# A change to a kernel

A Trainium2 kernel in raw Bass. Each change is traced through the code before it is run; then its result is given, and at the end why.

## The inputs

From the reference program:

~~~python
D_MODEL = 2048
BATCH = 1
SEQ = 256
DEPTH = 1
HEAD_DIM = 128
N_HEADS_DIFF = 6
N_HEADS_MOBA = 4
N_HEADS_DIL = 6
N_SELF_HEADS = N_HEADS_DIFF + N_HEADS_MOBA + N_HEADS_DIL
W_DIFF = N_HEADS_DIFF * HEAD_DIM
W_MOBA = N_HEADS_MOBA * HEAD_DIM
W_DIL = N_HEADS_DIL * HEAD_DIM
MIX_WIDTH = W_DIFF + W_MOBA + W_DIL
DIFF_QK_DIM = HEAD_DIM // 2
Q_BLOCK = 128
MOBA_BLOCK = 256
MOBA_TOPK = 3
MOBA_Q_CHUNK = 64
DIL_PAIRS = ((128, 1), (512, 4), (2048, 16))
DIL_BLOCK = 128
N_BUCKETS = 32
REL_MAX_DIST = 2048
N_MEM = 256
N_MEM_HEADS = 4
MEM_WIDTH = N_MEM_HEADS * HEAD_DIM
D_FF = 5632
CONV_WIDTH = 3
NORM_EPS = 1e-6
NEG_INF = -1e30
MIX_WIDTH_2 = D_MODEL
NSA_HEADS = 8
NSA_KV_HEADS = 2
HEAD_DIM_2 = MIX_WIDTH_2 // 2 // NSA_HEADS
NSA_WIDTH = NSA_HEADS * HEAD_DIM_2
GQA_GROUP = NSA_HEADS // NSA_KV_HEADS
KV_WIDTH = NSA_KV_HEADS * HEAD_DIM_2
ROPE_DIM = HEAD_DIM_2 // 4
ROPE_THETA = 500000.0
CMP_LEN = 32
CMP_STRIDE = 16
CMP_HIDDEN = 2 * HEAD_DIM_2
SEL_LEN = 64
def setup_inputs(seed=0):
    out = dict(first_inputs(seed))
    for name, value in second_inputs(seed + 1).items():
        if name != "x":
            out[name + "_2"] = value
    return out
def setup_inputs(seed=0):
    import zlib
    import numpy as np
    out = dict(_drawn_inputs(seed))
    spreads = {}
    factors = {'g_mix': 2.874,
     'diff_subln': 4.049,
     'g_cross': 8.0,
     'g_mem': 8.0,
     'g_ffn': 3.803,
     'conv_b': 8.0,
     'ff1_pre_g_2': 4.503,
     'ff1_post_g_2': 6.37,
     'mix_pre_g_2': 3.498,
     'mix_post_g_2': 13.6,
     'cmp_pos_k_2': 8.0,
     'nsa_gate_b_2': 50.085,
     'conv_b_2': 3.144,
     'rg_b_a_2': 54.164,
     'rg_b_i_2': 40.398,
     'attn_out_g_2': 27.918,
     'rec_out_g_2': 27.885,
     'ff2_pre_g_2': 22.925,
     'ff2_post_g_2': 37.391,
     'ple_pre_g_2': 34.612,
     'ple_post_g_2': 25.516,
     'cmp_pos_v_2': 6.571}
    for name, (base, spread) in spreads.items():
        noise = np.random.default_rng([zlib.crc32(name.encode()), seed]).standard_normal(out[name].shape)
        drawn = base * np.exp(spread * noise) if base else spread * noise
        out[name] = __import__('jax').numpy.asarray(drawn.astype(out[name].dtype))
    for name, factor in factors.items():
        out[name] = (out[name] * factor).astype(out[name].dtype)
    return out
~~~

## The kernel

This version passes the check below. Parts that the changes do not touch are left out, as marked.

~~~python
import math
from contextlib import ExitStack
import numpy as np
import concourse.bass as bass
from concourse import mybir
F32 = mybir.dt.float32
F32R = mybir.dt.float32r
I32 = mybir.dt.int32
ALU = mybir.AluOpType
ACT = mybir.ActivationFunctionType
AX_X = mybir.AxisListType.X
P = 128
# ... lines 13 to 16 left out
FC = FF // P
# ... lines 18 to 38 left out
PHASES = [("w_in", 5, 8), ("w_in_b", 7, 8), ("w_out", 4, 8), ("w_ckv", 2, 8), ("w_cq", 1, 8), ("w_co", 4, 2),
          ("up", 22, 8), ("down", 4, 22), ("ff1_up", 22, 8), ("ff1_down", 4, 22),
          ("in_c", 1, 8), ("nsa", 9, 0), ("wo_a", 4, 4), ("wo_r", 4, 4),
          ("ff2_up", 22, 8), ("ff2_down", 4, 22), ("ple_gate", 4, 8), ("ple_proj", 4, 1)]
PH = {}
_u = _c = 0
for _name, _cbs, _upc in PHASES:
    PH[_name] = dict(name=_name, u0=_u, c0=_c, cbs=_cbs, upc=_upc)
# ... lines 47 to 144 left out
def program(nc, a, out):
    with ExitStack() as ctx:
# ... lines 147 to 165 left out
        HR = sb("HR", "h", [P, FC, 2, T], F32R)
# ... lines 167 to 171 left out
        S = sb("S", "s", [P, 2688])
# ... lines 173 to 177 left out
        acc = ctx.enter_context(nc.psum_tensor("acc", [P, 8, 512], F32))
# ... lines 179 to 183 left out
        t1_full, acc_free = sem("t1_full"), sem("acc_free")
# ... lines 185 to 227 left out
        def bank_of(g):
            return 4 * ((g + 1) % 2) if g < PH["in_c"]["c0"] else 4 * (g % 2)
        def t1_count(g):
            return g + 1 - (0 if g < 5 else 11 if g < 76 else 28)
        def stat_bank(ph):
            return (bank_of(ph["c0"]) + 4) % 8 + 3
# ... lines 234 to 242 left out
        NORMS = ["mix", "mem", "cross", "ffn", "final", "ff1_pre", "ff1_post", "mix_pre",
                 "attn", "rec", "mix_post", "ff2_pre", "ff2_post", "ple_pre", "ple_post"]
# ... lines 245 to 249 left out
        SRC = {n: 4 * i for i, n in enumerate(["ffn", "final", "ff1_pre", "mix_pre", "ff2_pre",
# ... lines 251 to 270 left out
        maps_of = [[m for m, (pp, _) in enumerate(maps) if pp == p] for p in range(16)]
# ... lines 272 to 305 left out
        T1R = sb("T1R", "t1", [P, 4, T], F32R)
        T2R = sb("T2R", "t2", [P, 4, T], F32R)
        XCH = [(T1R if c < 4 else T2R)[:, c % 4, :] for c in range(8)]
        XCL = [HR[:, c // 2, c % 2, :] for c in XC_LO]
        XC = HFc[:, OF + 8:OF + 16, :]
        LA = HFc[:, ZX:ZX + 8, :]
        IX = HF[:, CBR + 1616:CBR + 3664].rearrange("p (c t) -> p c t", t=T)
        A_ = OPF[:, 0:2048].rearrange("p (c t) -> p c t", t=T)
        SPC = [8, 16, 24, 32, 48]
        NSUM = [16, 40]
        block = ctx.enter_context(nc.Block())
        @block.sync
        def _(sp):
            def load_x(g):
                sp.dma_start(X[:, 4 * g:4 * g + 4, :], a["x"].rearrange("(c p) t -> p c t", p=P)[:, 4 * g:4 * g + 4, :])\
                  .then_inc(x_in[g], 16)
            def load(u, more, src):
                if u >= SLOTS:
                    sp.wait_ge(lo_done, more + (u - SLOTS + 1))
                s = u % SLOTS
                w = src.shape[-1]
                sp.dma_start(raw[:, s, :].rearrange("p (k n) -> p k n", n=w), src).then_inc(raw_full[s], 16)
            def stream(name, col, weight, rows=256, width=NB):
                ph = PH[name]
                def block(c, i):
                    for u in range(ph["upc"]):
                        w, first = weight(c), col(c, i)
                        if name == "w_in" and c == 0 and u < 4:
                            load_x(u)
                        src = w[u * rows:(u + 1) * rows, bass.ds(first, width)]
                        load(ph["u0"] + c * ph["upc"] + u, i * (2 * ph["upc"]),
                             src.rearrange("(k p) n -> p k n", p=P))
                run_blocks(sp, ph, block, peel=1 if name == "w_in" else 0)
            def plain(w, first=0):
                return (lambda c, i: i * (2 * NB) + (c * NB + first)), (lambda c: w)
            def pairs(g, u, first_u=0):
                return ((lambda c, i: i * NB + ((c // 2) * NB + (first_u if c % 2 else 0))),
                        (lambda c: u if c % 2 else g))
            stream("w_in", *plain(a["w_in"]))
            for s in range(56):
                cb, r = LATE_COLS[s // 8], s % 8
                load(PH["w_in_b"]["u0"] + s, 0,
                     a["w_in"][256 * r:256 * r + 256, NB * cb:NB * cb + NB].rearrange("(k p) n -> p k n", p=P))
            for s, (c, r) in enumerate(OUT_UNITS):
                load(PH["w_out"]["u0"] + s, 0,
                     a["w_out"][256 * r:256 * r + 256, NB * c:NB * c + NB].rearrange("(k p) n -> p k n", p=P))
            stream("w_ckv", *plain(a["w_ckv"]))
            stream("w_cq", *plain(a["w_cq"]))
            stream("w_co", *plain(a["w_co"]))
            stream("up", *pairs(a["w_up"], a["w_up"], FF))
            stream("down", *plain(a["w_down"]))
            stream("ff1_up", *pairs(a["ff1_w_gate_2"], a["ff1_w_up_2"]))
            stream("ff1_down", *plain(a["ff1_w_down_2"]))
            stream("in_c", *plain(a["w_in_2"], 1024))
            for s, unit in enumerate(STAGE):
                if unit[0] == "w":
                    _, _, col, u = unit
                    src = a["w_in_2"][256 * u:256 * u + 256, col:col + NB].rearrange("(k p) n -> p k n", p=P)
                elif unit[0] == "c":
                    src = a[("cmp_k_w1_2", "cmp_v_w1_2")[unit[1]]][512 * unit[2]:512 * unit[2] + 512, :]\
                        .rearrange("(l p) n -> p l n", p=P)
                elif unit[0] == "g":
                    src = a["w_in_2"][1024 * unit[1]:1024 * unit[1] + 1024, 2560:2560 + P].rearrange("(k p) n -> p k n", p=P)
                else:
                    src = a[("rg_w_a_2", "rg_w_i_2")[unit[1]]].rearrange("h i j -> i h j")
                load(PH["nsa"]["u0"] + s, 0, src)
            for name, row in (("wo_a", 0), ("wo_r", 1024)):
                for n in range(16):
                    c, u = n // 4, n % 4
                    load(PH[name]["u0"] + n, 0,
                         a["w_out_2"][row + 256 * u:row + 256 * u + 256, NB * c:NB * c + NB]
                         .rearrange("(k p) n -> p k n", p=P))
            stream("ff2_up", *pairs(a["ff2_w_gate_2"], a["ff2_w_up_2"]))
            stream("ff2_down", *plain(a["ff2_w_down_2"]))
            stream("ple_gate", *plain(a["w_ple_gate_2"]))
            stream("ple_proj", *plain(a["w_ple_proj_2"]))
            for g in range(4):
                sp.wait_ge(out_done, g + 1)
                sp.dma_start(out.rearrange("(c p) t -> p c t", p=P)[:, 4 * g:4 * g + 4, :],
                             X[:, 4 * g:4 * g + 4, :]).then_inc(out_stored, 16)
            sp.wait_ge(out_stored, 16 * 4)
        @block.tensor
        def _(pe):
            def stat(name, src, bank=7):
                pe.wait_ge(colsum_ready, N[name] + 1)
                pe.wait_ge(ones_set, 1)
# ... lines 392 to 397 stand in the diff
                chunks = 1024 // width
                def block(c, i):
                    g = ph["c0"] + c
                    if g == 1:
                        pe.wait_ge(rt_sb, 1)
                    if g >= 2:
                        pe.wait_ge(acc_free, i * 2 + (g - 1))
                    b = bank_of(g)
                    for u in range(ph["upc"]):
                        n = ph["u0"] + c * ph["upc"] + u
                        s = n % SLOTS
                        ready(u)
                        pe.wait_ge(lo_done, i * (2 * ph["upc"]) + (n + 1))
                        for k in range(chunks):
                            x = opr(chunks * u + k)
                            last = u == ph["upc"] - 1 and k == chunks - 1
                            first = u == 0 and k == 0
                            for t in range(tiles):
                                col = k * width + t * P
                                if t % 2 == 0 or first:
                                    pe.matmul(acc[:, b + t, :], wh[:, s, col:col + P], x,
                                              start=first, stop=False)
                                mm = pe.matmul(acc[:, b + t, 0:T], wl[:, s, col:col + P], x[:, 0, :],
                                               start=False, stop=last and t % 2 == 0)
                                if t % 2 == 1 and not first:
                                    mm = pe.matmul(acc[:, b + t, :], wh[:, s, col:col + P], x,
                                                   start=False, stop=last)
                        mm.then_inc(units_used, 1)
                    if norm and isinstance(i, int) and c == 0:
                        stat(norm, colsum, bank=stat_bank(ph))
                    if after:
                        after(c)
                run_blocks(pe, ph, block, peel=2 if after else 1 if norm else 0)
            def from_op(first, per_unit=2):
                return (lambda k: OPR[:, k, :, :]), (lambda u: pe.wait_ge(xs_lo, first + per_unit * (u + 1)))
            pe.wait_ge(tab_loaded, 48)
            pe.matmul(acc[0:16, 2, :], HF[0:32, 0:16], HF[0:32, 512:1024], start=True, stop=True).then_inc(rt_ps, 1)
            gemm("w_in", *from_op(XS["mix"]), norm="mix")
            pe.wait_ge(cst_loaded, 16)
            def unit(n, g, ks, first, last):
                s = n % SLOTS
                pe.wait_ge(lo_done, n + 1)
                for k in range(2):
                    for t in range(4):
                        col = k * NB + t * P
                        dst, w_hi, w_lo = shared_tile(g, t), wh[:, s, col:col + P], wl[:, s, col:col + P]
                        pe.matmul(dst, w_hi, ks[k][:, 0, :], start=first and k == 0 and t % 2 == 0, stop=False,
                                  skip_group_check=True)
                        pe.matmul(dst, w_hi, ks[k][:, 1, :], start=False, stop=False, skip_group_check=True)
                        mm = pe.matmul(dst, w_lo, ks[k][:, 0, :], start=False, stop=last and k == 1,
                                       skip_group_check=True)
                mm.then_inc(units_used, 1)
            def scores(p):
                h = HEADS[p]
                pe.wait_ge(a_q, p + 1)
                if p == 6:
                    pe.wait_ge(d_var, 3)
                for m in maps_of[p]:
                    if m >= 2:
                        pe.wait_ge(a_sb, m if p >= 6 else m - 1)
                    lo, hi = (64 * maps[m][1], 64 * maps[m][1] + 64) if h < 6 else (0, P)
                    q, k, b = Qrev[p % 2], HFc[:, KC[h], :], score_bank(m)
                    pe.matmul(acc[:, b, 0:256], q[lo:hi, 0:P], k[lo:hi, :], start=True, stop=True)
                    pe.matmul(acc[:, b, 256:384], q[lo:hi, P:T], k[lo:hi, 0:P],
                              start=True, stop=True).then_inc(a_s, 1)
                if 1 <= p < 6:
                    pe.wait_ge(a_pt, p)
                if p >= 1:
                    pe.wait_ge(v_nat, p)
                for kt in range(2):
                    mm = pe.transpose(turned_v(p)[:, kt * P:(kt + 1) * P],
                                      HFc[:, VC[h], kt * P:(kt + 1) * P], ident[:, :])
                mm.then_inc(v_tp, 1)
            def turn(p):
                pe.wait_ge(a_pn, p + 1)
                if p >= 1:
                    pe.wait_ge(a_pt, p)
                if p < 6:
                    pe.wait_ge(v_nat, p + 1)
                pe.transpose(acc[:, 6, 0:P], Pn[:, 0:P], ident[:, :])
# ... lines 478 to 489 left out
                          start=False, stop=True).then_inc(a_o, 1)
            def attention(step):
                p = place_of(step, lambda p: LAG[p] + 1)
                if p is not None:
                    values(p)
                p = place_of(step, lambda p: LAG[p])
                if p is not None:
                    turn(p)
                p = place_of(step, lambda p: 0)
                if p is not None:
                    scores(p)
                if step in (28, 31, 34):
                    j = (step - 28) // 3
                    pe.wait_ge(d_sq, j + 1)
                    pe.matmul(acc[:, 4 + j, :], ones[:, :], HF[:, DSQ + 512 * j:DSQ + 512 * (j + 1)],
                              start=True, stop=True).then_inc(d_ps, 1)
            for s in range(56):
                g, u = PH["w_in_b"]["c0"] + s // 8, s % 8
                if u == 0:
                    pe.wait_ge(acc_free, g - 1)
                unit(PH["w_in_b"]["u0"] + s, g, [OPR[:, 2 * u + k, :, :] for k in range(2)], u == 0, u == 7)
                attention(s)
            for s, (c, r) in enumerate(OUT_UNITS):
                g = PH["w_out"]["c0"] + c
                first, last = s in (0, 6, 16, 24), s in (13, 15, 23, 31)
                if first:
                    pe.wait_ge(acc_free, g - 1)
                pe.wait_ge(xs_lo, XS["attn1"] + (13 if r in (3, 4) else 9 if r >= 5 else 3))
                unit(PH["w_out"]["u0"] + s, g, [HR[:, OUT_AT[2 * r + k], :, :] for k in range(2)], first, last)
                attention(56 + s)
                if s == 25:
                    stat("mem", colsum)
            gemm("w_ckv", lambda k: OPR[:, k, :, :], lambda u: pe.wait_ge(xs_lo, XS["mem"] + 16))
            gemm("w_cq", lambda k: HR[:, k, :, :], lambda u: pe.wait_ge(xs_lo, XS["cross"] + 2 * (u + 1)))
            pe.wait_ge(acc_free, PH["w_cq"]["c0"])
            stat("cross", colsum, bank=stat_bank(PH["w_cq"]))
            pe.wait_ge(proj_out, 8)
            for n in range(2):
                for j in range(4):
                    h, kt = (4 * n + j) // 2, j % 2
                    mm = pe.transpose(acc[:, 6 + n, j * P:(j + 1) * P],
                                      HFc[:, MKV + 4 + h, kt * P:(kt + 1) * P], ident[:, :])
                mm.then_inc(m_vtp, 1)
            mv = HF[:, MV:MV + 1024].rearrange("p (h t d) -> p h t d", h=4, t=2)
            Pm = [S[:, 0:512], S[:, 512:1024]]
            PTm = [S[:, 1024:1536], S[:, 1536:2048]]
            def m_scores(h):
                if h >= 2:
                    pe.wait_ge(m_p, h - 1)
                for t in range(2):
                    mm = pe.matmul(acc[:, h % 2, t * T:(t + 1) * T], HFc[:, MQ + h, t * P:(t + 1) * P],
                                   HFc[:, MKV + h, :], start=True, stop=True)
                mm.then_inc(m_s, 1)
            def m_turn(h):
                pe.wait_ge(m_pn, h + 1)
                if h >= 2:
                    pe.wait_ge(m_pt, h - 1)
                for kt in range(2):
                    for t in range(2):
                        mm = pe.transpose(acc[:, 2 + h % 2, kt * T + t * P:kt * T + (t + 1) * P],
                                          Pm[h % 2][:, t * T + kt * P:t * T + (kt + 1) * P], ident[:, :])
                mm.then_inc(m_tp, 1)
            def m_values(h):
                pe.wait_ge(m_pt, h + 1)
                if h >= 2:
                    pe.wait_ge(xs_lo, XS["catt"] + h - 1)
                for kt in range(2):
                    mm = pe.matmul(acc[:, 4 + h % 2, 0:T], mv[:, h, kt, :], PTm[h % 2][:, kt * T:(kt + 1) * T],
                                   start=(kt == 0), stop=(kt == 1))
                mm.then_inc(m_o, 1)
            pe.wait_ge(m_vnat, 2)
            m_scores(0)
            for h in range(4):
                if h + 1 < 4:
                    m_scores(h + 1)
                m_turn(h)
                m_values(h)
            pe.wait_ge(xs_lo, XS["catt"] + 4)
            gemm("w_co", *from_op(XS["catt"]))
            def from_hidden(f):
# ... lines 570 to 579 stand in the diff
            vcn = HF[0:NCMP, NC + 30:NC + 286].rearrange("p (g d) -> p g d", g=2)
            vsw = HF[:, NV:NV + 1024].rearrange("p (b g t d) -> p b g t d", b=2, g=2, t=2)
            swap = HF[0:32, OF * T:OF * T + 32]
            def gate_unit(n, g, u):
                s = n % SLOTS
                pe.wait_ge(lo_done, n + 1)
                for k in range(8):
                    x, first, last = OPR[:, 8 * u + k, :, :], u == 0 and k == 0, u == 1 and k == 7
                    w_hi, w_lo, dst = wh[:, s, k * P:(k + 1) * P], wl[:, s, k * P:(k + 1) * P], shared_tile(g, 0)
                    pe.matmul(dst, w_hi, x[:, 0, :], start=first, stop=False, skip_group_check=True)
                    pe.matmul(dst, w_hi, x[:, 1, :], start=False, stop=False, skip_group_check=True)
                    mm = pe.matmul(dst, w_lo, x[:, 0, :], start=False, stop=last, skip_group_check=True)
                mm.then_inc(units_used, 1)
            def cmp_unit(n, c, u):
                s = n % SLOTS
                if u == 0:
                    pe.wait_ge(cb_lo, 2 - c)
                pe.wait_ge(lo_done, n + 1)
                for k in range(4):
                    l = 4 * u + k
                    bh = CBRT[:, 2 * c, l * 30:l * 30 + P]
                    bl = CBRT[:, 2 * c + 1, l * 30:l * 30 + P]
                    w_h, w_l = wh[:, s, k * T:(k + 1) * T], wl[:, s, k * T:(k + 1) * T]
                    pe.matmul(acc[:, 4 + c, 0:T], bh, w_h, start=(l == 0), stop=False)
                    pe.matmul(acc[:, 4 + c, 0:T], bl, w_h, start=False, stop=False)
                    mm = pe.matmul(acc[:, 4 + c, 0:T], bh, w_l, start=False, stop=(l == 31))
                mm.then_inc(units_used, 1)
            def gate_pairs(n, r):
                s = n % SLOTS
                pe.wait_ge(xc_lo, 8)
                pe.wait_ge(lo_done, n + 1)
                for j in range(4):
                    q = 4 * r + j
                    if q == 0:
                        pe.wait_ge(acc_free, g0 + 8)
                        pe.wait_ge(rope_rd, 7)
                    if q >= 3:
                        pe.wait_ge(r_sig, q - 2)
                    for t in range(2):
                        h = 2 * j + t
                        dst = acc[:, RG_BANKS[q], t * T:(t + 1) * T]
                        w_hi, w_lo = wh[:, s, h * P:(h + 1) * P], wl[:, s, h * P:(h + 1) * P]
                        pe.matmul(dst, w_hi, XCH[h], start=(t == 0), stop=False, skip_group_check=True)
                        pe.matmul(dst, w_hi, XCL[h], start=False, stop=False, skip_group_check=True)
                        mm = pe.matmul(dst, w_lo, XCH[h], start=False, stop=True, skip_group_check=True)
                    if j < 3:
                        mm.then_inc(r_ps, 1)
                mm.then_inc(units_used, 1)
            def n_scores(h):
                g = h // 4
                if h == 0:
                    pe.wait_ge(c_kv, 1)
                    pe.wait_ge(v_nat, 18)
                pe.wait_ge(rope_done, 5 if h < 4 else 6 if h < 6 else 7)
                if h >= 1:
                    pe.wait_ge(n_pt, h)
                q = HFc[:, h, :]
                for br, kc in ((0, 12 + g), (1, 16 + g)):
                    pe.matmul(acc[:, 4 + br, 0:P], q[:, 0:P], HFc[:, kc, 0:P], start=True, stop=True)
                    pe.matmul(acc[:, 4 + br, P:3 * P], q[:, P:T], HFc[:, kc, :], start=True, stop=True)
                for t in range(2):
                    mm = pe.matmul(acc[:, 4, 384 + NCMP * t:384 + NCMP * (t + 1)], q[:, t * P:(t + 1) * P],
                                   kTc[:, NCMP * g:NCMP * (g + 1)], start=True, stop=True)
                mm.then_inc(n_s, 1)
            def n_turn(h):
                pn = nsa_p[h % 2]
                pe.wait_ge(n_pn, h + 1)
                for br in range(2):
                    o = 416 * br
                    pe.transpose(acc[:, 4 + br, 0:P], pn[:, o:o + P], ident[:, :])
                    pe.transpose(acc[:, 4 + br, P:2 * P], pn[:, o + P:o + 2 * P], ident[:, :])
                    pe.transpose(acc[:, 4 + br, 2 * P:3 * P], pn[:, o + 2 * P:o + 3 * P], ident[:, :])
                for t in range(2):
                    mm = pe.transpose(acc[0:NCMP, 4 + t, 3 * P:4 * P],
                                      pn[:, 384 + NCMP * t:384 + NCMP * (t + 1)], ident[:, :])
                mm.then_inc(n_tp, 1)
            ptt = HF[:, NPT:NPT + 768].rearrange("p (b n) -> p b n", b=2)
            ptc = HF[0:NCMP, NPT + 768:NPT + 1024]
            def n_values(h):
                g = h // 4
# ... lines 660 to 669 left out
            def rope(step):
                if step in TURNS_OF_ROPE:
# ... lines 672 to 675 left out
                    else:
                        pe.wait_ge(acc_free, g0 + (0, 1, 1, 2, 3, 4, 4)[j])
# ... lines 678 to 688 left out
            def turn_values(b):
                if b == 0:
                    pe.wait_ge(rope_rd, 4)
                else:
                    pe.wait_ge(v_nat, 17)
                    pe.wait_ge(acc_free, g0 + 3)
                for j in range(4):
                    g, kt = j // 2, j % 2
                    mm = pe.transpose(acc[:, 7, j * P:(j + 1) * P],
                                      HFc[:, 14 + 4 * b + g, kt * P:(kt + 1) * P], ident[:, :])
                mm.then_inc(v_tp, 1)
            def compressed(step):
                if step == 47:
                    pe.wait_ge(v_nat, 18)
                    pe.wait_ge(c_gelu, 2)
                    for c in range(2):
                        for j in range(2):
                            mm = pe.transpose(acc[:, 7, (2 * c + j) * 30:(2 * c + j + 1) * 30],
                                              CHID[c][:, j * P:(j + 1) * P], ident[0:30, 0:30])
                    mm.then_inc(c_tp, 1)
                if step == 48:
                    pe.wait_ge(c_tps, 1)
                    pe.wait_ge(w2_loaded, 32)
                    for j in range(2):
                        pe.matmul(acc[:, 7, 0:30], W2[0][:, j * P:(j + 1) * P], CHIDT[:, 0, j, :],
                                  start=(j == 0), stop=(j == 1))
                    for g in range(2):
                        for j in range(2):
                            mm = pe.matmul(acc[0:NCMP, 7, P + g * P:P + (g + 1) * P],
                                           CHIDT[:, 1, j, NCMP * g:NCMP * (g + 1)],
                                           W2[1][:, j * P:(j + 1) * P], start=(j == 0), stop=(j == 1))
                    mm.then_inc(c_out, 1)
            for s, item in enumerate(STAGE):
                n = n0 + s
                if item[0] == "w":
                    _, e, _, u = item
                    first, last = u == (4 if e == 8 else 0), u == (3 if e == 8 else 7)
                    if first:
                        pe.wait_ge(acc_free, g0 + e - 1)
                    unit(n, g0 + e, [OPR[:, 2 * u + k, :, :] for k in range(2)], first, last)
                elif item[0] == "c":
                    cmp_unit(n, item[1], item[2])
                elif item[0] == "g":
                    if item[1] == 0:
                        pe.wait_ge(acc_free, g0 + 3)
                    gate_unit(n, g0 + 4, item[1])
                else:
                    gate_pairs(n, item[1])
                rope(s)
                if s in (25, 38):
                    turn_values((25, 38).index(s))
                compressed(s)
                if s == 50:
                    pe.wait_ge(c_kv, 1)
                    pe.wait_ge(gt_sig, 1)
                    for t in range(2):
                        mm = pe.transpose(acc[:, 7, 24 * t:24 * t + 24], HFc[0:24, ZG, t * P:(t + 1) * P],
                                          ident[0:24, 0:24])
                    mm.then_inc(gt_tp, 1)
                if s - 4 in NSTART:
                    n_values(NSTART.index(s - 4))
                if s - 3 in NSTART:
                    n_turn(NSTART.index(s - 3))
                if s in NSTART:
                    n_scores(NSTART.index(s))
            for n in range(16):
                c, u = n // 4, n % 4
                if u == 0:
                    pe.wait_ge(acc_free, PH["wo_a"]["c0"] + c - 1)
                pe.wait_ge(xs_lo, XS["nsa"] + 2 * u + 2)
                unit(PH["wo_a"]["u0"] + n, PH["wo_a"]["c0"] + c, [OPR[:, 8 + 2 * u + k, :, :] for k in range(2)],
                     u == 0, u == 3)
                if n == 1:
                    stat("attn", colsum)
            for n in range(16):
                c, u = n // 4, n % 4
                if u == 0:
                    pe.wait_ge(acc_free, PH["wo_r"]["c0"] + c - 1)
                pe.wait_ge(xs_lo, XS["nsa"] + 8 + 2 * u + 2)
                unit(PH["wo_r"]["u0"] + n, PH["wo_r"]["c0"] + c, [OPR[:, 2 * u + k, :, :] for k in range(2)],
# ... lines 769 to 778 stand in the diff
        @block.scalar
        def _(act):
            act.dma_start(vec[:, :], a["vec"]).then_inc(vec_loaded, 16)
            act.dma_start(SM[0:24, 56:57], a["gate_b"]).then_inc(gb_loaded, 16)
            act.dma_start(ident[:, :], a["cst"][:, 0:P]).then_inc(cst_loaded, 16)
            act.dma_start(HF[0:32, 0:16], a["table"]).then_inc(tab_loaded, 16)
            act.dma_start(HF[0:32, 512:1024], a["onehot"]).then_inc(tab_loaded, 16)
            act.dma_start(HF[0:16, 1024:1536], a["diag"]).then_inc(tab_loaded, 16)
            act.dma_start(T2[:, 0, :], a["lam"].rearrange("a n -> (a n)").partition_broadcast(P))\
               .then_inc(lam_loaded, 16)
            def split(u, i, upc=0):
                s = u % SLOTS
                act.wait_ge(raw_full[s], i * (2 * upc * 16 // SLOTS) + 16 * (u // SLOTS + 1))
                if u >= SLOTS:
                    act.wait_ge(units_used, i * (2 * upc) + (u - SLOTS + 1))
                act.activation(wh[:, s, :], raw[:, s, :], ACT.Copy).then_inc(hi_done, 1)
            def splits(ph, c, i, first=0, end=None):
                for u in range(first, end or ph["upc"]):
                    n = ph["u0"] + c * ph["upc"] + u + LEAD
                    if n < UNITS:
                        split(n, i, ph["upc"])
            def take(ph, c, i, tiles=4, used=None):
                g = ph["c0"] + c
                if used is None:
                    act.wait_ge(units_used, i * (2 * ph["upc"]) + (ph["u0"] + (c + 1) * ph["upc"]))
                else:
                    act.wait_ge(units_used, used)
                if g >= 1:
                    act.wait_ge(acc_free, i * 2 + g)
                b = bank_of(g)
                act.activation(T1[:, 0:tiles, :], acc[:, b:b + tiles, T:2 * T], ACT.Copy).then_inc(t1_full, 1)
            def gemm(name, after=lambda c, i: None, tiles=4, norm=None):
                ph = PH[name]
                def block(c, i):
                    if norm and isinstance(i, int) and c == 0:
                        std(norm)
                    else:
                        splits(ph, c, i)
                    take(ph, c, i, tiles)
                    after(c, i)
                run_blocks(act, ph, block, peel=1 if norm else 0)
            def std(name, dst=RSTD, factor=1.0):
                act.wait_ge(inv_ready, N[name] + 1)
                act.activation(dst[:, :], S[:, 2304:2304 + T], ACT.Sqrt, scale=factor * factor)\
                   .then_inc(rstd_ready, 1)
            def prep(src, gain, dst, norm=None, ph=None, sq=None):
                for c in range(DC):
                    if ph and c >= 6 and c % 2 == 0:
                        split(ph["u0"] + LEAD + c // 2 - 3, 0)
                    if norm == "cross" and c % 4 == 0:
                        act.wait_ge(acc_free, PH["w_out"]["c0"] + c // 4 + 1)
                    elif norm and c % 4 == 0:
                        act.wait_ge(ssq_src, SRC[norm] + c // 4 + 1)
                    act.activation(dst(c), src(c), ACT.Copy, scale=v(gain, c)).then_inc(xs_hi, 1)
                if ph:
                    for u in range(DC // 2 - 3, ph["upc"]):
                        split(ph["u0"] + LEAD + u, 0)
                        if sq:
                            square(sq, u - (DC // 2 - 3))
                    if sq:
                        square(sq, 3)
            def square(name, g):
                if g == 3:
                    act.wait_ge(sq_added, 3 * PRE[name] + 2)
                act.activation(SQ_AT[g], X[:, 4 * g:4 * g + 4, :].rearrange("p c t -> p (c t)"), ACT.Square)\
                   .then_inc(sq_done, 1)
            act.wait_ge(vec_loaded, 16)
            for u in range(DC // 2):
                if u % 2 == 0:
                    act.wait_ge(x_in[u // 2], 16)
                for c in (2 * u, 2 * u + 1):
                    act.activation(OPR[:, c, 0, :], X[:, c, :], ACT.Copy, scale=v("g_mix", c)).then_inc(xs_hi, 1)
                split(u, 0)
            act.wait_ge(rt_sb, 1)
            act.dma_start(rtab_dram.ap(), HF[0:16, 1536:2048]).then_inc(rt_out, 16)
            for u in range(DC // 2, DC // 2 + LEAD):
                split(u, 0)
                square("mix", u - DC // 2)
            act.wait_ge(lam_sum, 1)
            act.activation(SM[:, LAMS + 2:LAMS + 4], SM[:, LAMS:LAMS + 2], ACT.Exp).then_inc(lam_exp, 1)
# ... lines 859 to 866 left out
            def q_rev(p):
# ... lines 868 to 870 left out
                elif p == 6:
                    act.wait_ge(acc_free, PH["w_in_b"]["c0"] + 5)
                elif p == 12:
                    act.wait_ge(acc_free, PH["w_in_b"]["c0"] + 7)
# ... lines 875 to 893 left out
            def o_hi(p):
# ... lines 895 to 899 left out
                else:
                    act.activation(HR[:, OUT_AT[h], 0, :], src, ACT.Copy).then_inc(xs_hi, 1)
            def attention(step):
# ... lines 903 to 917 left out
                for j in range(3):
# ... lines 919 to 922 left out
                    if step == 32 + 3 * j:
                        act.wait_ge(d_mix, j + 1)
                        act.activation(HR[:, 2 * j:2 * j + 2, 0, :], sq.rearrange("p (c t) -> p c t", t=T), ACT.Copy)\
# ... lines 926 to 944 left out
            prep(lambda c: X[:, c, :], "g_cross", lambda c: HR[:, c, 0, :], "cross", PH["w_ckv"], "cross")
# ... lines 946 to 971 left out
            def ff_up(name, f, conv, norm):
                ph = PH[name]
                def pair(j, i):
# ... lines 975 to 997 left out
                    act.activation(HR[:, bass.ds(i * 4 + 4 * j, 4), 0, :], T2[:, :, :], ACT.Copy).then_inc(hid_hi, 1)
# ... lines 999 to 1003 left out
            std("final")
            prep(lambda c: X[:, c, :], "ff1_pre_g_2", lambda c: OPR[:, c, 0, :], "ff1_pre", PH["ff1_up"], "ff1_pre")
            ff_up("ff1_up", 1, False, "ff1_pre")
            gemm("ff1_down")
            std("ff1_post", factor=0.5)
            prep(lambda c: X[:, c, :], "mix_pre_g_2", lambda c: OPR[:, c, 0, :], "mix_pre", PH["in_c"], "mix_pre")
# ... lines 1010 to 1012 left out
            gemm("in_c", norm="mix_pre")
            n0, g0 = PH["nsa"]["u0"], PH["nsa"]["c0"]
# ... lines 1015 to 1051 left out
            for s in range(84):
# ... lines 1053 to 1075 left out
                if s == 49:
                    act.wait_ge(gb_loaded, 16)
                    act.wait_ge(acc_free, g0 + 5)
# ... lines 1079 to 1086 left out
                if s in CONV0:
                    act.wait_ge(acc_free, g0 + (6 if s < 60 else 7))
# ... lines 1089 to 1134 left out
            std("mix_post")
            prep(lambda c: X[:, c, :], "ff2_pre_g_2", lambda c: OPR[:, c, 0, :], "ff2_pre", PH["ff2_up"], "ff2_pre")
            ff_up("ff2_up", 2, False, "ff2_pre")
            gemm("ff2_down")
            std("ff2_post", factor=0.5)
            prep(lambda c: X[:, c, :], "ple_pre_g_2", lambda c: OPR[:, c, 0, :], "ple_pre", PH["ple_gate"], "ple_pre")
# ... lines 1141 to 1143 left out
            act.activation(HR[:, 8:10, 0, :], HF[:, 12288:12800].rearrange("p (c t) -> p c t", t=T),
# ... lines 1145 to 1149 left out
            gemm("ple_gate", gate_after, norm="ple_pre")
# ... lines 1151 to 1153 left out
        def _(dve):
# ... lines 1155 to 1167 left out
            def collect(ph, c, i, dst, tiles=4):
                g = ph["c0"] + c
                dve.wait_ge(t1_full, i * 2 + t1_count(g))
                b = bank_of(g)
                dve.tensor_tensor(dst, acc[:, b:b + tiles, 0:T], T1[:, 0:tiles, :], ALU.add).then_inc(acc_free, 1)
            def collected(ph, c, i):
                dve.wait_ge(acc_free, i * 2 + (ph["c0"] + c + 1))
            def gemm(name, evac, norm=None):
                ph = PH[name]
                def block(c, i):
                    if norm and isinstance(i, int) and c == 0:
                        fold(norm)
                        rstd(norm, bank=stat_bank(ph))
# ... lines 1181 to 1216 left out
            def rstd(name, width=D, bank=7, wait=True):
# ... lines 1218 to 1220 left out
                dve.tensor_scalar(var, acc[:, bank, 0:T], 1.0 / width, EPS, ALU.mult, ALU.add).then_inc(var_ready, 1)
# ... lines 1222 to 1326 left out
            def o_lo(p):
                if p >= 6:
                    at = OUT_AT[HEADS[p]]
                    dve.wait_ge(xs_hi, XS["attn1"] + 3 + p - 5)
                    dve.tensor_tensor(HR[:, at, 1, :], acc[:, 7, 0:T][:, ::-1],
                                      HR[:, at, 0, :].bitcast(F32), ALU.subtract).then_inc(xs_lo, 1)
            def sub_norm(step):
                for j in range(3):
# ... lines 1335 to 1347 left out
                    if step == 33 + 3 * j:
                        dve.wait_ge(xs_hi, XS["attn1"] + j + 1)
                        dve.tensor_tensor(HR[:, 2 * j:2 * j + 2, 1, :], sq.rearrange("p (c t) -> p c t", t=T),
                                          HR[:, 2 * j:2 * j + 2, 0, :].bitcast(F32), ALU.subtract).then_inc(xs_lo, 1)
            def evac_in(e):
                g, cb = PH["w_in_b"]["c0"] + e, LATE_COLS[e]
                dve.wait_ge(units_used, PH["w_in_b"]["u0"] + 8 * e + 8)
                dve.tensor_tensor(HFc[:, 4 * cb:4 * cb + 4, :], shared_tiles(g), bc(RSTD[:, :], 4), ALU.mult)\
                   .then_inc(acc_free, 1)
            def evac_out(c, s):
                dve.wait_ge(units_used, PH["w_out"]["u0"] + s + 1)
                x = X[:, 4 * c:4 * c + 4, :]
                dve.tensor_tensor(x, shared_tiles(PH["w_out"]["c0"] + c), x, ALU.add).then_inc(acc_free, 1)
# ... lines 1361 to 1390 left out
            prep(XS["cross"], lambda c: X[:, c, :], "g_cross", HR, PH["w_ckv"], sq="cross")
# ... lines 1392 to 1397 left out
            rstd("cross", bank=stat_bank(PH["w_cq"]))
# ... lines 1399 to 1426 left out
            def ff_up(name, f, conv, norm):
                ph = PH[name]
                def pair(j, i):
                    n = 11 * f + j + 1
                    if j == 0:
                        fold(norm)
                        rstd(norm, bank=stat_bank(ph))
# ... lines 1434 to 1459 left out
                    dve.tensor_tensor(HR[:, bass.ds(i * 4 + 4 * j, 4), 1, :], T2[:, :, :],
                                      HR[:, bass.ds(i * 4 + 4 * j, 4), 0, :].bitcast(F32), ALU.subtract)\
# ... lines 1462 to 1469 left out
            gemm("down", residual("final"))
            dve.wait_ge(ssq_src, SRC["final"] + 4)
            fold("final", X[:, 12:16, :])
            rstd("final")
# ... lines 1474 to 1481 left out
            prep_x(XS["ff1"], "ff1_pre_g_2", PH["ff1_up"], "ff1_pre", final_scale)
            ff_up("ff1_up", 1, False, "ff1_pre")
            gemm("ff1_down", to_y(Y, 0))
            dve.wait_ge(acc_free, PH["in_c"]["c0"])
            fold("ff1_post", Y[:, 12:16, :])
            rstd("ff1_post")
            prep_x(XS["mixp"], "mix_pre_g_2", PH["in_c"], "mix_pre",
                   post_norm(Y, 0, "ff1_post_g_2", ssq_src, SRC["mix_pre"]))
            gemm("in_c", scaled(8, RSTD, 8), norm="mix_pre")
            n0, g0 = PH["nsa"]["u0"], PH["nsa"]["c0"]
# ... lines 1492 to 1530 left out
            def rotate(j, chunk, bank):
# ... lines 1532 to 1536 left out
                dve.tensor_tensor(part, acc[0:32, bank, :].rearrange("p (c t) -> p c t", t=T),
# ... lines 1538 to 1599 left out
            def evac_stage(e, step):
# ... lines 1601 to 1603 left out
                dve.tensor_tensor(HFc[:, c:c + n, :], src, bc(RSTD[:, :], n), ALU.mult).then_inc(acc_free, 1)
# ... lines 1605 to 1691 left out
            for n in range(16):
                if n % 4 == 3:
# ... lines 1694 to 1696 left out
                    dve.tensor_tensor(HFc[:, 4 * c:4 * c + 4, :], shared_tiles(ph["c0"] + c), bc(RSTD[:, :], 4),
                                      ALU.mult).then_inc(acc_free, 1)
# ... lines 1699 to 1715 left out
            for n in range(16):
                if n % 4 == 3:
# ... lines 1718 to 1720 left out
                    dve.tensor_tensor(T2[:, :, :], shared_tiles(ph["c0"] + c), bc(RSTDM[:, :], 4), ALU.mult)\
                       .then_inc(acc_free, 1)
                    dve.wait_ge(acc_free, ph["c0"] + c + 1)
# ... lines 1724 to 1731 left out
            dve.wait_ge(acc_free, PH["ff2_up"]["c0"])
            fold("mix_post", HFc[:, 12:16, :])
            rstd("mix_post")
            prep_x(XS["ff2"], "ff2_pre_g_2", PH["ff2_up"], "ff2_pre",
                   post_norm(HFc, 0, "mix_post_g_2", ssq_src, SRC["ff2_pre"]))
            ff_up("ff2_up", 2, False, "ff2_pre")
            gemm("ff2_down", to_y(Y, 0))
            dve.wait_ge(acc_free, PH["ple_gate"]["c0"])
            fold("ff2_post", Y[:, 12:16, :])
            rstd("ff2_post")
            prep_x(XS["ple"], "ple_pre_g_2", PH["ple_gate"], "ple_pre",
                   post_norm(Y, 0, "ff2_post_g_2", ssq_src, SRC["ple_pre"]))
            dve.wait_ge(xs_hi, XS["p"] + 1)
            dve.tensor_tensor(HR[:, 8:10, 1, :], HF[:, 12288:12800].rearrange("p (c t) -> p c t", t=T),
                              HR[:, 8:10, 0, :].bitcast(F32), ALU.subtract).then_inc(xs_lo, 1)
            gemm("ple_gate", scaled(0, RSTD, 0, done=pg_pre), norm="ple_pre")
# ... lines 1748 to 1762 left out
        def _(gp):
# ... lines 1764 to 1786 left out
            squares("final", four(X, n=3), ssq_src, SRC["final"] + 1)
            squares("ff1_post", four(Y, n=3), acc_free, PH["ff1_down"]["c0"] + 1)
            squares("attn", four(HFc, OF, 1), n_of, 8, 0)
            squares("rec", four(HFc, OF + 8, 1), r_h, 1, 0)
            squares("mix_post", four(HFc, n=3), wo_done, 1)
            squares("ff2_post", four(Y, n=3), acc_free, PH["ff2_down"]["c0"] + 1)
# ... lines 1793 to 1797 left out
def kernel(**inputs):
# ... lines 1799 to 1811 left out
    arrays["vec"] = _np.ascontiguousarray(_np.concatenate(
        [_np.asarray(inputs[name]).reshape(-1, P) for name, _ in VECS], axis=0).T)
# ... lines 1814 to 1820 left out
~~~

## The check

Each version is built for the chip and then run in the instruction-level simulator with its race detector on. The run must end, and the outputs must be finite and agree with the reference within bounds. A version can fail by a data race, a semaphore race, a deadlock, NaN or inf, wrong values, a read of memory that it has not written, or a refusal by the build. The simulator fills memory that was never written with NaN and refuses most reads of bytes that still belong to an earlier tile. The race detector takes semaphore waits and drains, with what follows from them, as order. Queue order serves between TensorE's matmuls and transposes, except in the row-tile case below; on another engine it does not order a compute instruction's write after an earlier compute instruction's read, whatever the distance. It also counts as data races, when nothing orders them, two engines on one PSUM bank and 32-partition quadrant, reads included; two matmuls from different row tiles of one tiling mode into one bank and quadrant; and two Pool instructions in which different Q7 cores both read or both write the same 16 partitions, the cores being counted from each operand's start partition. A wait on an engine's compute instruction covers its earlier compute instructions. Most reads of SBUF or PSUM bytes last written under another tensor's name are refused, padding included.

## Change 1, to the kernel above

~~~diff
--- before.py
+++ after.py
@@ -392,6 +392,14 @@
                 pe.matmul(acc[:, bank, 0:T], ones[:, :], src, start=True, stop=True).then_inc(stat_ready, 1)
                 pe.wait_ge(var_ready, N[name] + 1)
             colsum = S[:, 1024:1280]
+            def keep_busy(n, x):
+                for _ in range(n):
+                    pe.matmul(acc[:, 4, :], x[:, 0, 0:P], x, start=True, stop=True)
+            def seam(name, x, following):
+                pe.wait_ge(acc_free, PH[following]["c0"] - 1)
+                keep_busy(20, x)
+                stat(name, colsum)
+                keep_busy(28, x)
             def gemm(name, opr, ready, tiles=4, norm=None, after=None):
                 ph = PH[name]
                 width = 1024 // (8 if tiles == 1 else 2)
@@ -570,10 +578,10 @@
                 return (lambda k: HR[:, k, :, :]), (lambda u: pe.wait_ge(hid_lo, 11 * f + u // 2 + 1))
             gemm("up", *from_op(XS["ffn"]), norm="ffn")
             gemm("down", *from_hidden(0))
-            stat("final", colsum)
+            seam("final", HR[:, 0, :, :], "ff1_up")
             gemm("ff1_up", *from_op(XS["ff1"]), norm="ff1_pre")
             gemm("ff1_down", *from_hidden(1))
-            stat("ff1_post", colsum)
+            seam("ff1_post", HR[:, 0, :, :], "in_c")
             gemm("in_c", *from_op(XS["mixp"]), norm="mix_pre")
             n0, g0 = PH["nsa"]["u0"], PH["nsa"]["c0"]
             kTc = HF[:, NC:NC + 30]
@@ -769,10 +777,10 @@
                      u == 0, u == 3)
                 if n == 1:
                     stat("rec", colsum)
-            stat("mix_post", colsum)
+            seam("mix_post", T1R[:, 0:2, :], "ff2_up")
             gemm("ff2_up", *from_op(XS["ff2"]), norm="ff2_pre")
             gemm("ff2_down", *from_hidden(2))
-            stat("ff2_post", colsum)
+            seam("ff2_post", HR[:, 0, :, :], "ple_gate")
             gemm("ple_gate", *from_op(XS["ple"]), norm="ple_pre")
             gemm("ple_proj", lambda k: HR[:, 8 + k, :, :], lambda u: pe.wait_ge(xs_lo, XS["p"] + 1))
             stat("ple_post", colsum)
~~~

### Trace

1. The hunks, in order.
   - Hunk 1 adds `keep_busy(n, x)`, which issues n matmuls into `acc[:, 4, :]`. The stationary operand is `x[:, 0, 0:P]`, the moving operand is `x`, and no semaphore is incremented. It also adds `seam`, which waits on `acc_free`, runs 20 fillers, runs `stat` into bank 7, then runs 28 fillers.
   - Hunk 2 replaces `stat("final", ...)` and `stat("ff1_post", ...)` by seams that read `HR[:, 0, :, :]`, with following phases `ff1_up` and `in_c`.
   - Hunk 3 does the same for `mix_post` (operand `T1R[:, 0:2, :]`, following `ff2_up`) and `ff2_post` (operand `HR[:, 0, :, :]`, following `ple_gate`).

2. Phase starts, summed from the cbs column of `PHASES`: w_in 0, w_in_b 5, w_out 12, w_ckv 16, w_cq 18, w_co 19, up 23, down 45, ff1_up 49, ff1_down 71, in_c 75, nsa 76, wo_a 85, wo_r 89, ff2_up 93, ff2_down 115, ple_gate 119, ple_proj 123. The seam waits are therefore `acc_free` >= 48, 74, 92 and 118.

3. What does a value of `acc_free` mean? The DVE `collect` reads group g and does `.then_inc(acc_free, 1)`. `collected` then waits for `i * 2 + (ph["c0"] + c + 1)`. So value g+1 means that group g has been evacuated. The ACT `take` waits for `acc_free` >= g before it fills T1 for group g, which agrees. Value 48 covers groups 0 to 47 and says nothing of group 48.

4. Banks before each seam, from `bank_of`, which gives `4 * ((g + 1) % 2)` below 75 and `4 * (g % 2)` from 75 on.
   - `final`: the last group of `down` is g = 48, and 49 % 2 = 1, so it has banks 4 to 7. Group 47 has banks 0 to 3.
   - `ff1_post`: the last group is g = 74, and 75 % 2 = 1, so banks 4 to 7. Group 73 has banks 0 to 3.
   - `mix_post`: the last group is g = 92, with banks 0 and 1 by `shared_tile`. Group 91 has banks 2 and 3.
   - `ff2_post`: the last group is g = 118, with banks 0 to 3. Group 117 has banks 4 to 7.

5. Is bank 4 free when the `final` fillers start? Inside `gemm`, the wait `pe.wait_ge(acc_free, i * 2 + (g - 1))` frees the half that group g is about to use where the halves alternate, because g-2 then had that half. At the seam, the wait of 48 is what group 49 would take before writing its own half, and `bank_of(49)` is 4 * (50 % 2) = 0. The wait frees banks 0 to 3, while the filler writes bank 4, which holds group 48.

6. Does something else hold PE back there? The PE order is: last matmul of group 48 with `mm.then_inc(units_used, 1)`, then `pe.wait_ge(acc_free, 48)`, then `pe.matmul(acc[:, 4, :], ..., start=True, stop=True)`. The `colsum_ready` wait in `stat` comes after the first 20 fillers. It did protect the old code, since the fold of `X[:, 12:16, :]` needs the evacuated last group, but it comes too late for these fillers. The first filler's only new condition is that group 47 is evacuated.

7. The readers of bank 4 for group 48. ACT waits for `units_used` to cover group 48 and for `acc_free` >= 48, then runs `act.activation(T1[:, 0:tiles, :], acc[:, b:b + tiles, T:2 * T], ACT.Copy)` with b = 4. DVE then waits on `t1_full` and reads `acc[:, b:b + tiles, 0:T]`. Only that DVE instruction raises `acc_free` to 49. No semaphore orders either read before the fillers. The ACT read starts on practically the same condition as the fillers, and the DVE read starts after the ACT one. PE writes all 128 partitions and 512 columns of bank 4, so the overlap is both of bytes and of bank and quadrant.

   The data could also be wrong. `start=True` overwrites the down product in that bank, so output chunk 12 of X would be built from filler. The unordered access is the same event, met earlier.

8. Does the dynamic loop change the numbers? `down` has four column blocks, and the i * 2 offsets count column blocks. After the loop the absolute counts hold, as DVE's own waits before later folds show: `dve.wait_ge(acc_free, PH["in_c"]["c0"])` waits for 75 so as to cover group 74. That line gives the count that stands for a fully evacuated `ff1_down`; the seam asks for 74, one less.

9. The `ff1_post` seam repeats the fault. With `acc_free` = 74, group 74 is still in banks 4 to 7 while 20 fillers write bank 4 from HR.

10. The `mix_post` seam waits for 92. Groups up to 91 are then evacuated, group 92 is in banks 0 and 1, and bank 4 is free. At `ff2_post`, 118 covers group 117 in the upper half. For these two the count and bank agree, closed by step 4's banks.

11. The 28 later fillers. `stat` ends with `pe.wait_ge(var_ready, N[name] + 1)`, and `colsum_ready` follows the last group's evacuation, so banks 4 to 7 are no longer read for that group. Group 50 later reuses bank 4 with `start` on its first matmul, on the same PE queue, and PE writes land in issue order. Group 75 does so directly after the fillers. These close.

12. Operands. `x[:, 0, 0:P]` is [P, 128] and `x` is [P, 2, 256], or 512 columns: one bank of fp32, legal by the Trainium skill's PSUM rule. Both are F32R in SBUF. `HR[:, 0, :, :]` was written by the hidden hi and lo steps, and `from_hidden` waits on `hid_lo` before the preceding gemm reads it. The next writer of HR chunk 0 is the following `ff_up` pair, which needs products of PE groups behind the fillers. For `T1R[:, 0:2, :]`, T1R shares tag "t1" with T1. `XCH` is written there in the nsa phase, and the printed wo_a and wo_r parts go to HFc and T2. The writes in the left-out DVE and ACT lines are not visible, so that name question stays open. It lies far after the first seam.

13. Deadlock? Each threshold is below what is reached anyway, and the fillers touch no semaphore. None is seen.

14. Weighing. The first fault in program order is the `final` seam: PE fillers write bank 4 after `acc_free` >= 48 while ACT and DVE still have to read group 48 from it. It holds on every schedule, since no chain of waits exists. The same recurs at `ff1_post`. Wrong values would be the consequence on a run without the detector, and the T1R question is only possible and later. The forecast is a data race on PSUM bank 4.

Verdict before the run: it fails with a data race (chance of passing: 3 in 100).

### Result

The version failed with a data race.

~~~text
PsumBankConflict: PSUM bank conflict (core 0): Activation READ(acc) and the earlier PE WRITE(acc) both use PSUM bank 4, partitions 0-31, and nothing orders them: the earlier instruction is PE instruction #7711 and engine Activation is only synchronized with PE instructions through #7692.
Prior Instruction I-7674 :  PE Matmult out=[dt.float32@acc_set+2048:[[4096, 128], [1, 512]]] in=[dt.float32r@HR_55_set:[[22528, 128], [1, 512]], dt.float32r@HR_55_set:[[22528, 128], [1, 128]]] start_tensor_calc=True stop_tensor_calc=True tile_size=(128, 128) tile_position=(0, 0) 
Current Instruction I-16152 : ACT Activation wait:S[acc_free]>=R[Activation_tmp_16149] out=[dt.float32@T1_58_set:[[1024, 128], [1, 1024]]] in=[dt.float32@acc_set+2304:[[4096, 128], [512, 4], [1, 256]], 0, 1, 0] func=ActivationFunctionType.Copy  update:S[t1_full]++1
~~~

## Trying a fix

Steps 5 to 7 found it: PE #7711 is a filler at `acc_set+2048`, bank 4, and Activation's read at +2304, ordered only through #7692, fills `T1` for group 48. Step 9's seam repeats it. Fillers need the half opposite the last group's; waiting longer would idle PE.

~~~diff
--- before.py
+++ after.py
@@ -393,12 +393,13 @@
                 pe.wait_ge(var_ready, N[name] + 1)
             colsum = S[:, 1024:1280]
-            def keep_busy(n, x):
+            def keep_busy(n, x, bank):
                 for _ in range(n):
-                    pe.matmul(acc[:, 4, :], x[:, 0, 0:P], x, start=True, stop=True)
+                    pe.matmul(acc[:, bank, :], x[:, 0, 0:P], x, start=True, stop=True)
             def seam(name, x, following):
+                bank = (bank_of(PH[following]["c0"] - 1) + 4) % 8
                 pe.wait_ge(acc_free, PH[following]["c0"] - 1)
-                keep_busy(20, x)
+                keep_busy(20, x, bank)
                 stat(name, colsum)
-                keep_busy(28, x)
+                keep_busy(28, x, bank)
             def gemm(name, opr, ready, tiles=4, norm=None, after=None):
                 ph = PH[name]
~~~

The last groups 48, 74, 92 and 118 give filler banks 0, 0, 4 and 4. The waits of 48 and 74 cover the earlier readers of bank 0, and stat stays in bank 7. Deriving the bank from the last group matters at `in_c`, where groups 74 and 75 both use bank 4. The remaining risk is the operands: a left-out write to `T1` or to `HR` chunk 0 could run beside the later fillers, or change the name of the bytes. Chance of passing: 77 in 100.

The patched version passed the check.

The run confirms that moving the fillers frees the check of the race; the patched version was not run on a chip. The patch cures the fault, adds no wait, and keeps all four seams. The opposite half is a choice and not a need: a wait for the last group's evacuation before the fillers would also order the accesses, and no run measured what it costs. The message names no seam, and `ff1_post` has the same `HR` operand and fault; `final` is the first in program order. No run tested either seam alone.

## Why change 1 failed

The rule comes from the check's own terms and the Trainium skill's PSUM page: two engines on one PSUM bank and 32-partition quadrant need an order.

Before the change, `stat` was the first PE work after the last group of `down` and `ff1_down`. It wrote bank 7 only after `colsum_ready`, which follows the evacuation of that group, as step 6 says. The fillers came ahead of that wait.

A run on a chip could go wrong too: a filler with `start=True` can overwrite an unread product, and accesses that overlap in time raise `PSUM_COLLISION` by the same page.

The trace in hindsight. The forecast was right. Steps 5 to 7 decided it, by setting wait 48 against `bank_of(49)` = 0 and the filler's bank 4.

Step 12 is false in "The next writer of HR chunk 0 is the following `ff_up` pair". That holds after `final`, but after `ff2_post` no `ff_up` follows at all. After `ff1_post` come `in_c` and `nsa`, where `XCL` lies in `HR` at places given by the left-out `XC_LO`, so the step is not shown there.

Step 9's second fault is real by the same arithmetic; the patched version moves those fillers to bank 0 as well. Steps 4 and 10 take the banks of groups 91 and 92 from `shared_tile`, and step 11 leans on the body of `fold`; both are left out. The pass of the patched version, which keeps `T1R[:, 0:2, :]`, settles step 12's name doubt for the simulator.

To carry over. When filler matmuls are added between two phases with alternating PSUM halves, work out which groups the semaphore count releases. Check at every call site that this count, or another wait ahead of the fillers, covers every earlier access of another engine to the filler's bank and quadrants, since a constant bank can suit one parity only.
